# A change to a kernel

A Trainium2 kernel in raw Bass for eight cores. Each change is traced through the code before it is run; then its result is given, and at the end why.

## The inputs

From the reference program:

~~~python
D_MODEL = 1024
BATCH = 1
SEQ = 512
DEPTH = 1
NORM_EPS = 1e-6
RW_HEADS = 8
RW_HEAD_DIM = 64
RW_WIDTH = RW_HEADS * RW_HEAD_DIM
DECAY_LORA = 64
AAA_LORA = 64
GATE_LORA = 160
RW_GN_EPS = 64e-5
RW_SHIFT_WIDTH = 3 * RW_WIDTH + DECAY_LORA + AAA_LORA + GATE_LORA
MLA_HEADS = 8
QK_NOPE = 64
QK_ROPE = 32
V_DIM = 64
Q_LORA = 384
KV_LORA = 256
ROPE_BASE = 10000.0
Q_BLOCK = 128
ATTN_SCALE = 1.0 / math.sqrt(QK_NOPE + QK_ROPE)
IN_WIDTH = RW_SHIFT_WIDTH + Q_LORA + KV_LORA + QK_ROPE + 2 * D_MODEL
PEER_HEADS = 8
N_KEYS = 128
N_EXPERTS = N_KEYS * N_KEYS
PEER_TOPK = 16
D_QUERY = 256
TOKEN_BLOCK = 128
kernel_name = "hybrid_rwkv7_mla_peer_block"
~~~

The reference program's inputs, by name, type and shape, before any split over the cores:

~~~text
x: float32 [1, 512, 1024]
positions: int32 [1, 512]
norm1_w: float32 [1024]
w_in: float32 [1024, 4544]
rw_mu: float32 [1824]
rw_w0: float32 [512]
rw_w2: float32 [64, 512]
rw_a0: float32 [512]
rw_a2: float32 [64, 512]
rw_g2: float32 [160, 512]
rw_k_k: float32 [512]
rw_k_a: float32 [512]
rw_r_k: float32 [8, 64]
rw_ln_w: float32 [512]
rw_ln_b: float32 [512]
rw_w_o: float32 [512, 1024]
mla_q_norm_w: float32 [384]
mla_w_uq: float32 [384, 768]
mla_kv_norm_w: float32 [256]
mla_w_ukv: float32 [256, 1024]
mla_qn_nope_w: float32 [64]
mla_qn_pe_w: float32 [32]
mla_kn_nope_w: float32 [64]
mla_kn_pe_w: float32 [32]
mla_w_o: float32 [512, 1024]
w_out: float32 [1024, 1024]
norm2_w: float32 [1024]
peer_w_query: float32 [1024, 2048]
peer_sub_keys: float32 [8, 2, 128, 128]
peer_u: float32 [16384, 1024]
peer_v: float32 [16384, 1024]
~~~

## The kernel

This version passes the check below. Parts that the changes do not touch are left out, as marked.

~~~python
from contextlib import ExitStack
import numpy as np
import concourse.bass as bass
from concourse import mybir
F32 = mybir.dt.float32
F16 = mybir.dt.float16
I32 = mybir.dt.int32
U32 = mybir.dt.uint32
ALU = mybir.AluOpType
ACT = mybir.ActivationFunctionType
AX = mybir.AxisListType
NCORES = 8
P = 128
T = 512
# ... lines 15 to 18 left out
RT = RW // P
C = 64
NCH = T // C
NPR = NCH * RT
HALF = [slice(0, 64), slice(64, 128)]
GN_EPS = 64e-5
Q_LORA, KV_LORA, ROPE = 384, 256, 32
# ... lines 26 to 35 left out
OWN = slice(T - C, T)
# ... lines 37 to 51 left out
def constant_array():
# ... lines 53 to 61 left out
    half = ROPE // 2
# ... lines 63 to 82 left out
    def link(ins):
        n[0] += 1
        ins.then_inc(sem, 1)
        eng.wait_ge(sem, n[0])
    return link
def diagonal(bd, e):
    return bd[HALF[e], :, HALF[e]]
# ... lines 90 to 93 left out
def phase_trunk(nc, k, io):
    ps, own, small = k.ps, OWN, k.small
    fold, ident, ones, head_ones = map(k.const, ("fold_twice", "ident", "ones", "head_ones"))
    fold = fold[:, 0:C]
    head_of = head_ones[:, ::C]
    rope = slice(0, ROPE)
# ... lines 100 to 109 left out
    w2a2, narrow_w = k.view(26, [RW]), {"kpe": k.view(28, [KT, ROPE]), "gd1": k.view(31, [KT, ROPE])}
    raw_own, diff_own, sg, rk = k.view(30, [2, C + 2]), k.view(30 + 132 / 256, [C]), k.view(25, [2, C]), k.view(24, [RT, C])
    kp_own, keep = k.bonus, small[:, 96:100]
    key, v, kvd, kpe, qd = k.key, k.v, k.kvd, k.kpe, k.qd
# ... lines 114 to 117 left out
    bt, kt = k.view(162.25, [NPR, C]), k.view(178.25, [NPR, C])
    GR = 4
    GP = NPR // GR
    AakT, Kt = ([k.view(base + 2 * s, [GP, C]) for s in range(2)] for base in (64, 80))
    Vt = [k.view(88, [GP, C]), k.view(38, [GP, C])]
    ArkT, ArbT, Vt_last = k.view(20, [RT, C]), k.view(24, [RT, C]), k.view(50, [RT, C])
    KV, Bt, RV = k.view(90, [NPR, C]), k.view(114, [NPR, C]), k.view(130, [NPR, C])
    AabT, A_level = k.view(98, [NPR, C]), [k.view(kb, [NPR, C]) for kb in (8, 40, 106, 122, 154.25)]
    Tm, TmT, X = k.view(0, [NPR, C]), k.view(186.25, [NPR, C]), [k.view(138 + 2 * s, [GP, C]) for s in range(2)]
    ST, W, R, SA, tmp = *(k.view(52 + n, [RT, C]) for n in range(4)), k.view(44, [RT, C])
    K, V = k.view(162.25, [PAIRS, T]), k.view(170.25, [TT, HEADS * NOPE])
    down_sq, k_sq = k.view(122, [KVT, T]), [k.view(26, [T]), k.view(194.25, [T])]
    w_ukv, w_uqn, w_uqp = k.view(72, [KVT, 2 * HEADS * NOPE]), k.view(80, [QT, HEADS * NOPE]), k.view(86, [QT, HEADS * ROPE])
    qn, qn_sq, qn_sd, q_bd, qpe = (k.view(64 + kb, shape) for kb, shape in ((0, [PAIRS, C]), (1, [PAIRS, C]), (2, [PAIRS, C]), (3, [PAIRS, P]), (5, [HEADS, C])))
    q_down_sq, q_down_rstd = k.view(128, [QT, C]), k.view(25.5, [C])
    qpe_sq, qpe_sd, turned = (k.view(kb, [HEADS, C]) for kb in (142, 88, 48))
    kpe_sq, kpe_turned = k.view(126, [T]), k.view(48, [T])
    probs, probsT, diag = k.view(138, [2, T]), k.view(142, [2, TT, P]), k.view(45, [2, P])
    mask, oT = k.view(40, [T]), k.view(51, [RT, C])
    mx, nb, rs, ri = (small[:, 80 + 4 * n:84 + 4 * n] for n in range(4))
    y_state, y, dev, dev_sq, yn, yg = (k.view(kb, [RT, C]) for kb in (53, 44, 54, 46, 47, 36))
    y_sum, y_mean, y_var, y_sd, y_rstd = (small[:, 100 + 4 * n:104 + 4 * n] for n in range(5))
    gates, mla_part, rwkv_part, mixed, mixedT = k.view(32, [2, T]), k.view(38, [T]), k.view(138, [T]), k.view(140, [T]), k.view(142, [RT, P])
    xo = k.view(16, [KT, C])
    w_gate = [k.view(kb, [2 * D]) for kb in (56, 178.25, 98, 8, 72, 80, 106, 122)]
# ... lines 143 to 146 left out
    tile_dst = {"wa": wa, "kpe": kpe, "gd0": sg[:, 0], "gd1": sg[:, 1]}
# ... lines 148 to 151 left out
    for j in range(KVT):
        tile_dst[f"kv{j}"] = kvd[:, j]
# ... lines 154 to 169 left out
    def level_mask(name, rows, n):
        m = k.const(name)[rows]
        return m.unsqueeze(1).to_broadcast([m.shape[0], n, C])
    def group(x, g):
        return x[:, g * GP:(g + 1) * GP]
    def bank(n, rows=slice(0, P), cols=GP * C):
        return ps[rows, n, 0:cols].rearrange("p (n t) -> p n t", t=C)
# ... lines 177 to 183 stand in the diff
    with nc.Block() as block:
        S = lambda names: map(k.sem, names.split())
        x_ld, w_ld, gate_ld, w_out_ld = ([k.sem(f"{name}{s}") for s in range(n)] for name, n in (
            ("x_ld", KT // 2), ("w_ld", NRAW), ("gate_ld", KT), ("w_out_ld", KT // 2)))
        small_ld, lora_ld, ukv_ld, up_ld, mask_ld, w_b_ld, w_a_ld = S(
# ... lines 189 to 201 left out
        kK_done, V_done, bB_done, RV_done, KV_done, own_pairs_done = S(
            "kK_done V_done bB_done RV_done KV_done own_pairs_done")
        ak_out, K_out, Vt_out, ab_out, B_out, RV_out, KV_out, ark_out = S(
            "ak_out K_out Vt_out ab_out B_out RV_out KV_out ark_out")
        level_ready, t_out, tt_out, x_done, x_out, t_done, vlast_out = S(
            "level_ready t_out tt_out x_done x_out t_done vlast_out")
# ... lines 208 to 213 left out
        mla_pe, MLA_PE = k.sem("mla_pe"), in_order("down_sums kv_columns kpe_columns kpe_swap q_up qpe_up q_sums qpe_sums qpe_swap")
        mla_act, MLA_ACT = k.sem("mla_act"), in_order("kvd_squares qd_squares kpe_squares kvd_sd kpe_sd qd_sd q_out qpe_out k_sd q_sd qpe_sd")
        mla_dve, MLA_DVE = k.sem("mla_dve"), in_order("down_inverse kvd0 kvd1 qd0 qd1 qd2 kpe_normed kpe k_inverse q qpe_normed qpe")
# ... lines 217 to 220 left out
        def _(sp):
# ... lines 222 to 225 left out
            sp.dma_start(pos[rope], io["positions"].to_broadcast([ROPE, T])).then_inc(small_ld, 16)
            for n, name in enumerate(streamed):
# ... lines 228 to 230 left out
                if n == NRAW - 1:
                    sp.dma_start(w2a2[0:64], io["rw_w2"]).then_inc(lora_ld, 16)
                    sp.dma_start(w2a2[64:128], io["rw_a2"]).then_inc(lora_ld, 16)
                    sp.dma_start(narrow_w["kpe"], io["w_kpe"]).then_inc(lora_ld, 16)
# ... lines 235 to 243 left out
            sp.wait_ge(KV_done, GR)
            sp.dma_start(w_uqn, io["w_uq_nope"]).then_inc(up_ld, 16)
            sp.wait_ge(RV_done, GR)
# ... lines 247 to 256 left out
            sp.wait_ge(mla_pe, MLA_PE["qpe_up"])
# ... lines 258 to 260 left out
            for b in range(2):
                sp.dma_start(k.norm2_rows[HALF[b]], io["norm2_rows"][b:b + 1].to_broadcast([C, T])).then_inc(mask_ld, 16)
# ... lines 263 to 278 left out
            def query_load(l):
                for half in range(2):
                    sp.dma_start(k.w_q[l][half], io["w_q"][l, half]).then_inc(k.w_q_ld[l], 16)
# ... lines 282 to 295 left out
        def _(pe):
            def project(n):
# ... lines 298 to 302 left out
                for f in range(KT):
# ... lines 304 to 306 left out
                    for w, xs in ((w_hi, x_hi), (w_hi, x_lo), (w_lo, x_hi)):
                        last = pe.matmul(ps[0:m, 1 + n % NB, 0:cols.stop - cols.start], w[:, n % NPART, f, 0:m], xs[:, f, cols],
                                         start=f == 0 and w is w_hi and xs is x_hi, stop=f == KT - 1 and w is w_lo)
                last.then_inc(tile_done, 1)
            def columns_of(rows_, out):
                return pe.matmul(out, rows_.to_broadcast([P, out.shape[0]]), ident, start=True, stop=True)
# ... lines 313 to 318 left out
            for t in range(TT):
                last = columns_of(small[:, t:t + 1], ps[:, 7, t * P:(t + 1) * P])
            last.then_inc(rstd_done, 1)
            def down_sums():
                pe.wait_ge(mla_act, MLA_ACT["kpe_squares"])
# ... lines 324 to 327 left out
                for t in range(TT):
                    pe.matmul(ps[:, 7, TT + t:TT + t + 1], kpe_sq[rope, t * P:(t + 1) * P], ones[rope, 0:1], start=True, stop=True)
                for f in range(QT):
                    last = pe.matmul(ps[:, 7, C:2 * C], ones, q_down_sq[:, f], start=f == 0, stop=f == QT - 1)
                last.then_inc(mla_pe, 1)
# ... lines 333 to 349 stand in the diff
                    pe.wait_ge(lora_ld, 96)
                    pe.wait_ge(tw_ready, 1)
                    for j in range(RT):
                        pe.matmul(ps[:, 4 + j], w2a2[0:64, j * P:(j + 1) * P], wa[0:64], start=True, stop=True).then_inc(z_done, 1)
                if name == "k2":
# ... lines 355 to 364 left out
                if name == "r3":
                    pe.wait_ge(inv_ready, 1)
                    for j in range(RT):
                        for t in range(TT):
                            at_ = 8 + (t * RT + j) * 2
                            for e in range(2):
                                last = columns_of(small[:, at_ + e:at_ + e + 1], ps[HALF[e], 4 + j, t * P:(t + 1) * P])
# ... lines 372 to 379 left out
            pe.wait_ge(rk_ready, RT)
            pe.wait_ge(out_ready, NT - 1)
            pe.matmul(ps[:, 2, 0:RT * C], head_ones, rk.rearrange("p j t -> p (j t)"), start=True, stop=True).then_inc(rk_done, 1)
            def products(bank_, stationary, moving, n, s_at, m_at):
                for q in range(n):
# ... lines 385 to 390 stand in the diff
            pe.wait_ge(at_ready, RT)
            pe.wait_ge(kt_ready, 1)
            pe.wait_ge(rt_own_ready, 1)
            pe.wait_ge(bt_ready, 1)
            products(5, kt, k.rt, RT, LAST * RT, 0).then_inc(own_pairs_done, 1)
            products(6, bt, k.rt, RT, LAST * RT, 0).then_inc(own_pairs_done, 1)
            down_sums()
            pe.wait_ge(g_out, 1)
            pe.wait_ge(out_ready, NT)
            for g in range(GR):
# ... lines 401 to 422 stand in the diff
                if g:
# ... lines 424 to 434 stand in the diff
                    pe.wait_ge(V_done, GR)
                    pe.wait_ge(Vt_out, GR)
                    pe.wait_ge(RV_out, GR)
                if j >= 2:
                    pe.wait_ge(k_out, j - 1)
                for f in range(KVT):
                    last = pe.matmul(ps[:, 4 + j % 2], w_ukv[:, f, j * P:(j + 1) * P], kvd[:, f], start=f == 0, stop=f == KVT - 1)
# ... lines 442 to 449 left out
            def q_up():
# ... lines 451 to 455 left out
                last.then_inc(mla_pe, 1)
            def qpe_up():
                pe.wait_ge(k_out, PAIRS - 1)
                for h in range(HEADS):
                    for f in range(QT):
                        last = pe.matmul(ps[rope, 4, h * C:(h + 1) * C], w_uqp[:, f, h * ROPE:(h + 1) * ROPE], qd[:, f], start=f == 0, stop=f == QT - 1)
                last.then_inc(mla_pe, 1)
            def q_sums():
                pe.wait_ge(mla_act, MLA_ACT["q_out"])
                pe.matmul(ps[:, 7, 0:RT * C], head_ones, qn_sq.rearrange("p j t -> p (j t)"), start=True, stop=True).then_inc(mla_pe, 1)
                pe.wait_ge(mla_act, MLA_ACT["qpe_out"])
                pe.wait_ge(k_out, PAIRS)
                pe.matmul(ps[rope, 5], k.const("pe_ones")[rope], qpe_sq[rope].rearrange("p h t -> p (h t)"), start=True, stop=True).then_inc(mla_pe, 1)
            def k_columns(j):
                if j == 0:
                    pe.wait_ge(mla_dve, MLA_DVE["k_inverse"])
                    pe.wait_ge(mla_act, MLA_ACT["qpe_out"])
                if j >= 2:
                    pe.wait_ge(k_ready, j - 1)
                for t in range(TT):
                    at_ = 48 + (j * TT + t) * 2
                    for e in range(2):
                        last = columns_of(small[:, at_ + e:at_ + e + 1], ps[HALF[e], 4 + 2 * (j % 2), t * P:(t + 1) * P])
                last.then_inc(k_inv_done, 1)
            def qpe_swap():
                pe.wait_ge(mla_dve, MLA_DVE["qpe_normed"])
                pe.wait_ge(mla_act, MLA_ACT["qpe_sd"])
                pe.matmul(ps[rope, 7], k.const("rope_swap")[rope], qpe[rope].rearrange("p h t -> p (h t)"), start=True, stop=True).then_inc(mla_pe, 1)
            def v_tile(t):
                if t == 0:
                    pe.wait_ge(ukv_ld, 16)
                    pe.wait_ge(mla_dve, MLA_DVE["qd2"])
                    pe.wait_ge(KV_out, GR)
                elif t == 1:
                    pe.wait_ge(mla_dve, MLA_DVE["kpe"])
                else:
                    pe.wait_ge(v_out, t - 1)
                for f in range(KVT):
                    last = pe.matmul(ps[:, 6 + t % 2], kvd[:, f, t * P:(t + 1) * P], w_ukv[:, f, HEADS * NOPE:], start=f == 0, stop=f == KVT - 1)
# ... lines 495 to 512 left out
            def first_product(n):
# ... lines 514 to 521 left out
                products(n % 2, A_level[level], Tm, GP, g * GP, g * GP).then_inc(x_done, 1)
            def second_product(m):
                g = m % GR
                pe.wait_ge(x_out, m + 1)
                pe.wait_ge(tt_out, m + 1)
                if m >= NX + 2:
                    pe.wait_ge(tt_out, GR + m - 1)
                elif m >= 2:
                    pe.wait_ge(t_out, GR + m - 1)
# ... lines 531 to 536 stand in the diff
                    last = products(2 + m % 2, X[m % 2], TmT, GP, 0, g * GP)
                last.then_inc(t_done, 1)
            for n in range(NX + GR + LAG):
                if n < NX + GR:
                    first_product(n)
# ... lines 542 to 544 left out
            def gate_piece(n):
                f, side = divmod(n, 2)
# ... lines 547 to 550 left out
                if n == 1:
                    pe.wait_ge(mla_dve, MLA_DVE["qpe"])
                for b in range(2):
                    at_ = side * D + b * T
                    last = pe.matmul(ps[HALF[b], 6 + side], xo[:, f], w_gate[f][:, at_:at_ + T], start=f == 0, stop=f == KT - 1)
                last.then_inc(gate_done, 1)
            def scores(j):
                if j == 0:
                    pe.wait_ge(mla_dve, MLA_DVE["q"])
                    pe.wait_ge(k_ready, PAIRS)
                    pe.wait_ge(mla_dve, MLA_DVE["kpe"])
                    pe.wait_ge(mla_dve, MLA_DVE["qpe"])
# ... lines 563 to 565 left out
                pe.matmul(ps[:, 4], qpe[rope, 2 * j:2 * j + 2].rearrange("p h t -> p (h t)"), kpe[rope], start=False, stop=True).then_inc(s_scored, 1)
# ... lines 567 to 587 left out
            for c in range(NCH):
# ... lines 589 to 591 left out
                if c:
                    pe.wait_ge(s_out, c)
                    products(0, at, ST, RT, c * RT, 0).then_inc(r_done, 1)
                    gate_piece(next(pieces))
                    pe.wait_ge(r_out, c)
                products(1, TmT, R if c else RV, RT, c * RT, 0).then_inc(sa_done, 1)
# ... lines 598 to 601 left out
                if c < LAST:
# ... lines 603 to 605 left out
                    products(2, Bt, SA, RT, c * RT, 0).then_inc(s_done, 1)
# ... lines 607 to 612 left out
            pe.wait_ge(vlast_out, 1)
# ... lines 614 to 620 left out
            products(2, ArbT, SA, RT, 0, 0).then_inc(tail_pe, 1)
# ... lines 622 to 638 left out
            for half, bank_ in ((0, 5), (1, 0)):
                pe.wait_ge(tail_dve, TAIL_DVE[f"mixed{half}"])
# ... lines 641 to 658 left out
        def _(act):
            def split_hi(n):
# ... lines 661 to 670 left out
                act.activation(w_hi[:, n % NPART, :, 0:tile_m(name)], tile_raw(name), ACT.Copy, scale=SCALE).then_inc(w_hi_ready, 1)
# ... lines 672 to 678 left out
            act.activation(small[:, 4:8], ps[:, 0, 0:TT], ACT.Sqrt, scale=1.0 / D, bias=k.eps[:, 0:1]).then_inc(rt_ready, 1)
            for n in range(1, NPART - 1):
                split_hi(n)
            for n in range(KT):
                act.wait_ge(xn_ready, n + 1)
                act.activation(x_hi[:, n], xn[:, n], ACT.Copy).then_inc(hi_ready, 1)
            def beside(name):
# ... lines 686 to 688 left out
                if name == "k1":
                    act.wait_ge(lo_ready, KT // 2)
                    act.wait_ge(lo_pool_ready, KT // 2)
                    for j in range(RT):
                        act.wait_ge(z_done, j + 1)
                        act.activation(lw[:, j], ps[:, 4 + j], ACT.Sigmoid, bias=k.vec("rw_w0", j)).then_inc(sw_ready, 1)
                if name == "k2":
                    for j in range(RT):
                        act.wait_ge(za_done, j + 1)
                        act.activation(a[:, j], ps[:, 4 + j], ACT.Sigmoid, bias=k.vec("rw_a0", j)).then_inc(a_ready, 1)
# ... lines 699 to 701 left out
                if name == "k3":
                    act.wait_ge(mix_done, S_AT["k3"] + 1)
                    for j in range(RT):
                        act.activation(kk2[:, j], key[:, j], ACT.Square, scale=k.vec("rw_k_k", j)).then_inc(kk2_ready, 1)
# ... lines 706 to 712 left out
                if name == "r2":
                    act.activation(ex[:, :], ex[:, :], ACT.Exp).then_inc(ex_ready, 1)
                    act.wait_ge(ss_ready, 1)
                    act.activation(small[:, 8:40], small[:, 8:40], ACT.Sqrt).then_inc(norm_ready, 1)
                if name == "r1":
                    act.wait_ge(g_done, 1)
                    act.activation(k.g[:, :, :], own_view(0), ACT.Copy).then_inc(g_out, 1)
                if name == "v1":
                    act.wait_ge(kt_ready, 1)
                    act.wait_ge(bt_ready, 1)
                    act.activation(down_sq[:, :], kvd[:, :], ACT.Square).then_inc(mla_act, 1)
                if name == "q2":
                    act.wait_ge(out_ready, T_AT["q2"] + 1)
                    act.activation(q_down_sq[:, :], qd[:, :], ACT.Square).then_inc(mla_act, 1)
                    act.activation(kpe_sq[rope], kpe[rope], ACT.Square).then_inc(mla_act, 1)
                if name == "r3":
                    act.wait_ge(ang_ready, 2)
                    for table in (k.sin, k.cos):
                        act.activation(table[rope], table[rope], ACT.Sin).then_inc(rope_ready, 1)
            for n, name in enumerate(TILES):
# ... lines 733 to 737 left out
                if name not in shifted:
                    act.activation(tile_dst[name][0:m], out[:, 1:C + 1] if is_own(name) else out, ACT.Copy, scale=1 / SCALE).then_inc(out_ready, 1)
                elif is_own(name):
                    act.activation(raw_own[0:m, raw_slot[name], 0:C + 1], out[:, 0:C + 1], ACT.Copy, scale=1 / SCALE).then_inc(out_ready, 1)
                else:
                    act.activation(raw[raw_slot[name]][:, 1:T + 1], out, ACT.Copy, scale=1 / SCALE).then_inc(out_ready, 1)
                beside(name)
            act.wait_ge(mla_pe, MLA_PE["down_sums"])
            act.activation(small[:, 40:44], ps[:, 7, 0:TT], ACT.Sqrt, scale=1.0 / KV_LORA, bias=k.eps[:, 0:1]).then_inc(mla_act, 1)
            act.activation(small[:, 44:48], ps[:, 7, TT:2 * TT], ACT.Sqrt, scale=1.0 / ROPE, bias=k.eps[:, 0:1]).then_inc(mla_act, 1)
            act.activation(q_down_rstd, ps[:, 7, C:2 * C], ACT.Sqrt, scale=1.0 / Q_LORA, bias=k.eps[:, 0:1]).then_inc(mla_act, 1)
            for g in range(GR):
# ... lines 750 to 756 stand in the diff
                        act.wait_ge(KV_done, g - 1)
                    if first_bank and g == 0:
                        act.wait_ge(decay_ready, 1)
                        act.wait_ge(rt_own_ready, 1)
                    for half in (1, 0):
                        if half == 0:
# ... lines 763 to 771 stand in the diff
                    act.activation(V[:, t], ps[:, 6 + t % 2], ACT.Copy).then_inc(v_out, 1)
                if n in (2, 3, 5, 6):
                    j = (2, 3, 5, 6).index(n)
                    act.wait_ge(k_done, j + 1)
                    if j >= 2:
                        act.wait_ge(k_ss_done, j - 1)
                    act.activation(K[:, j], ps[:, 4 + j % 2], ACT.Copy)
                    act.activation(k_sq[j % 2], ps[:, 4 + j % 2], ACT.Square).then_inc(k_out, 1)
                if n == 7:
                    act.wait_ge(mla_pe, MLA_PE["q_up"])
                    act.activation(qn_sq[:, :], own_view(7), ACT.Square)
                    act.activation(qn[:, :], own_view(7), ACT.Copy).then_inc(mla_act, 1)
                if n == 8:
                    act.wait_ge(mla_pe, MLA_PE["qpe_up"])
                    heads = ps[rope, 4].rearrange("p (h t) -> p h t", t=C)
                    act.activation(qpe_sq[rope], heads, ACT.Square)
                    act.activation(qpe[rope], heads, ACT.Copy).then_inc(mla_act, 1)
                if n == 9:
                    act.wait_ge(k_ss_done, PAIRS)
                    act.activation(small[:, 48:80], ps[:, 6, 0:2 * TT * PAIRS], ACT.Sqrt, scale=1.0 / NOPE, bias=k.eps[:, 0:1]).then_inc(mla_act, 1)
                if n == 11:
                    act.wait_ge(mla_pe, MLA_PE["q_sums"])
                    act.activation(qn_sd[:, :], own_view(7), ACT.Sqrt, scale=1.0 / NOPE, bias=k.eps[:, 0:1]).then_inc(mla_act, 1)
                    act.wait_ge(mla_pe, MLA_PE["qpe_sums"])
                    act.activation(qpe_sd[rope], ps[rope, 5].rearrange("p (h t) -> p h t", t=C), ACT.Sqrt, bias=k.eps[rope, 0:1]).then_inc(mla_act, 1)
            for n in range(NX + GR + LAG):
                if n < NX + GR:
# ... lines 799 to 801 left out
                    act.activation(X[n % 2], bank(n % 2), ACT.Copy).then_inc(x_out, 1)
# ... lines 803 to 809 left out
            def turned_out(j):
# ... lines 811 to 813 left out
                act.activation(probsT[:, j % 2], ps[:, 5].rearrange("p (t c) -> p t c", c=P), ACT.Copy).then_inc(pt_out, 1)
            def heads_out(j):
                act.wait_ge(o_done, j + 1)
                act.activation(oT[:, j], ps[:, 3, 0:C], ACT.Copy).then_inc(o_out, 1)
            act.wait_ge(v_done, TT)
            act.activation(small[:, 126:127], k.eps[:, 0:1], ACT.Exp)
# ... lines 820 to 829 left out
            act.activation(y_state[:, :], own_view(5), ACT.Copy).then_inc(tail_act, 1)
# ... lines 831 to 835 left out
            act.activation(mixedT[:, 2:4], ps[:, 0, 0:2 * P].rearrange("p (i c) -> p i c", c=P), ACT.Copy).then_inc(tail_act, 1)
        @block.vector
        def _(dve):
# ... lines 839 to 859 left out
            dve.reciprocal(small[:, 0:4], small[:, 4:8]).then_inc(rinv_ready, 1)
# ... lines 861 to 863 left out
            for n in range(KT):
                dve.scalar_tensor_tensor(xn[:, n], x[:, n], k.vec("norm1_w", n), ps[:, 7], ALU.mult, ALU.mult).then_inc(xn_ready, 1)
# ... lines 866 to 870 left out
            def beside(name):
# ... lines 872 to 880 left out
                if name == "k3":
# ... lines 882 to 884 left out
                    for j in range(RT):
                        dve.tensor_scalar(a_mod[:, j], a[:, j], k.vec("rw_k_a", j), keep[:, j:j + 1], ALU.mult, ALU.add).then_inc(am_ready, 1)
                if name == "r2":
# ... lines 888 to 890 left out
                    dve.tensor_scalar(small[:, 8:40], ps[:, 4, 0:2 * TT * RT], 1e-24, None, ALU.max).then_inc(ss_ready, 1)
                    dve.wait_ge(norm_ready, 1)
                    dve.reciprocal(small[:, 8:40], small[:, 8:40]).then_inc(inv_ready, 1)
                if name == "r3":
                    dve.wait_ge(ex_in, 1)
                    for j in range(RT):
                        dve.wait_ge(inv_done, j + 1)
                        dve.scalar_tensor_tensor(kk[:, j], key[:, j], k.vec("rw_k_k", j), ps[:, 4 + j], ALU.mult, ALU.mult).then_inc(kk_ready, 1)
# ... lines 899 to 905 left out
                if name == "v1":
                    dve.wait_ge(an_ready, 1)
                    dve.tensor_tensor(by_unit(bt), by_chunk(kk), by_chunk(a_neg), ALU.mult).then_inc(bt_ready, 1)
# ... lines 909 to 911 left out
                if name == "q0":
                    dve.wait_ge(kp_ready, 1)
                    dve.wait_ge(mix_done, S_AT["r3"] + 1)
                    for j in range(RT):
                        dve.scalar_tensor_tensor(rk[:, j], k.r[:, j], k.vec("rw_r_k", j), kp_own[:, j], ALU.mult, ALU.mult).then_inc(rk_ready, 1)
                    dve.tensor_tensor(k.rt[:, :, :], k.r[:, :, :], ea[:, :, own], ALU.mult).then_inc(rt_own_ready, 1)
            def token_shift(name):
                m, s, n = tile_m(name), raw_slot[name], C if is_own(name) else T
                side = raw_own[0:m, s] if is_own(name) else raw[s]
# ... lines 921 to 924 left out
                dve.tensor_tensor(by, side[:, 0:n], side[:, 1:n + 1], ALU.subtract).then_inc(diff_ready, 1)
                dve.wait_ge(diff_ready, S_AT[name] + 1)
                dve.scalar_tensor_tensor(tile_dst[name][0:m], by, k.vec(*tile_mu[name])[0:m], side[:, 1:n + 1], ALU.mult, ALU.add).then_inc(mix_done, 1)
# ... lines 928 to 936 left out
            for n, dst in enumerate((ArkT, ArbT)):
                dve.wait_ge(own_pairs_done, n + 1)
                dve.tensor_tensor(dst, bank(5 + n, cols=RT * C), level_mask("upto", slice(0, P), RT), ALU.mult).then_inc(ark_out, 1)
            dve.wait_ge(mla_act, MLA_ACT["kpe_sd"])
            dve.reciprocal(small[:, 40:48], small[:, 40:48]).then_inc(mla_dve, 1)
            for g in range(GR):
                dve.wait_ge(kK_done, g + 1)
                if g >= 2:
                    dve.wait_ge(RV_done, g - 1)
                for half in range(2):
                    if half:
                        dve.wait_ge(K_out, 2 * g + 1)
                    dve.tensor_tensor(half_group(AakT[g % 2], 0, half), unit_part(0, half, 1), level_mask("strict", slice(0, P), GP // 2), ALU.mult).then_inc(ak_out, 1)
                dve.wait_ge(bB_done, g + 1)
                for half in range(2):
                    if half:
                        dve.wait_ge(B_out, 2 * g + 1)
                    dve.tensor_tensor(half_group(AabT, g, half), unit_part(2, half, 1), level_mask("strict", slice(0, P), GP // 2), ALU.mult).then_inc(ab_out, 1)
                dve.wait_ge(ab_out, 2 * g + 2)
                link(dve.tensor_tensor(group(TmT, g), group(AabT, g), level_mask("level1_t", slice(0, P), GP), ALU.mult))
                dve.tensor_tensor(group(TmT, g), group(TmT, g), fold.unsqueeze(1).to_broadcast([P, GP, C]), ALU.add).then_inc(tt_out, 1)
# ... lines 958 to 979 stand in the diff
                if n == 9:
                    dve.wait_ge(mla_act, MLA_ACT["k_sd"])
                    dve.reciprocal(small[:, 48:80], small[:, 48:80]).then_inc(mla_dve, 1)
                if n in (12, 13, 15, 16):
                    j = (12, 13, 15, 16).index(n)
                    dve.wait_ge(k_inv_done, j + 1)
                    dve.scalar_tensor_tensor(K[:, j], K[:, j], k.vec("kn_nope_w"), ps[:, 4 + 2 * (j % 2)], ALU.mult, ALU.mult).then_inc(k_ready, 1)
                if n == 11:
                    dve.wait_ge(mla_act, MLA_ACT["q_sd"])
                    link(dve.reciprocal(qn_sd[:, :], qn_sd[:, :]))
                    dve.wait_ge(q_zero, 1)
                    for e in range(2):
                        last = dve.scalar_tensor_tensor(diagonal(q_bd, e), qn[HALF[e]], k.vec("qn_nope_w")[HALF[e]], qn_sd[HALF[e]], ALU.mult, ALU.mult)
                    last.then_inc(mla_dve, 1)
                if n in (14, 17):
                    own_heads = slice((n - 14) // 3 * HEADS // 2, ((n - 14) // 3 + 1) * HEADS // 2)
                    dve.wait_ge(mla_act, MLA_ACT["qpe_sd"])
                    link(dve.reciprocal(qpe_sd[rope, own_heads], qpe_sd[rope, own_heads]))
                if n == 17:
                    dve.scalar_tensor_tensor(qpe[rope], qpe[rope], k.vec("qn_pe_w")[rope], qpe_sd[rope], ALU.mult, ALU.mult).then_inc(mla_dve, 1)
                if n == 20:
                    own_of = lambda table: table[rope, own].unsqueeze(1).to_broadcast([ROPE, HEADS, C])
                    dve.wait_ge(mla_pe, MLA_PE["qpe_swap"])
                    link(dve.tensor_tensor(turned[rope], ps[rope, 7].rearrange("p (h t) -> p h t", t=C), own_of(k.sin), ALU.mult))
                    link(dve.tensor_tensor(qpe[rope], qpe[rope], own_of(k.cos), ALU.mult))
                    dve.tensor_tensor(qpe[rope], qpe[rope], turned[rope], ALU.add).then_inc(mla_dve, 1)
            for n in range(NX + GR + LAG):
# ... lines 1007 to 1010 left out
                if 0 <= m < NX:
                    dve.tensor_tensor(group(Tm, g), bank(2 + m % 2), group(Tm, g), ALU.add).then_inc(t_out, 1)
                    dve.wait_ge(t_out, GR + m + 1)
                    dve.transpose(group(TmT, g).rearrange("p n t -> p (n t)"), group(Tm, g).rearrange("p n t -> p (n t)")).then_inc(tt_out, 1)
                if m >= NX:
                    dve.tensor_tensor(group(TmT, g), bank(2 + m % 2), group(TmT, g), ALU.add).then_inc(tt_out, 1)
# ... lines 1017 to 1024 left out
            def bottom(j):
# ... lines 1026 to 1029 left out
                dve.tensor_scalar(diag[:, j % 2], ident, ri[:, j:j + 1], None, ALU.mult).then_inc(diag_ready, 1)
            for c in range(NCH):
                now = slice(c * RT, (c + 1) * RT)
                if c:
                    dve.wait_ge(r_done, c)
                    dve.tensor_tensor(R, bank(0, cols=RT * C), RV[:, now], ALU.add).then_inc(r_out, 1)
# ... lines 1036 to 1040 left out
                dve.tensor_copy(SA, bank(1, cols=RT * C)).then_inc(sa_out, 1)
# ... lines 1042 to 1050 left out
                if c < LAST - 1:
                    dve.wait_ge(s_out, c + 1)
                    dve.tensor_tensor(W, ST, KV[:, (c + 1) * RT:(c + 2) * RT], ALU.add).then_inc(w_add, 1)
# ... lines 1054 to 1095 left out
        def _(pool):
# ... lines 1097 to 1104 left out
            for t, (table, quarter) in enumerate(((k.sin, 0.0), (k.cos, 0.25))):
# ... lines 1106 to 1115 left out
                pool.tensor_scalar(table[rope], table[rope], float(np.float32(3.1415925)), -float(np.float32(3.1415925)), ALU.min, ALU.max).then_inc(ang_ready, 1)
# ... lines 1117 to 1129 left out
            pool.tensor_tensor(by_unit(kt), by_chunk(key), by_chunk(k_neg), ALU.mult).then_inc(kt_ready, 1)
# ... lines 1131 to 1133 left out
            pool.wait_ge(mla_pe, MLA_PE["down_sums"])
            for g in range(GR):
                pool.wait_ge(ab_out, 2 * g + 2)
                for level, dst in zip(LEVELS[1:], A_level):
                    pool.tensor_tensor(group(dst, g), group(AabT, g), level_mask(f"level{level}_t", slice(0, P), GP), ALU.mult).then_inc(level_ready, 1)
            pool.wait_ge(RV_done, GR)
            pool.memset(q_bd[:, :], 0.0).then_inc(q_zero, 1)
            pool.wait_ge(q_zero, 1)
def phase_peer(nc, k, io):
# ... lines 1143 to 1159 left out
    ps = k.ps
    fold = k.const("fold_twice")[:, 0:C]
    iota = k.const("iota").unsqueeze(1).to_broadcast([P, TOPK, TOPK])
    with nc.Block() as block:
# ... lines 1164 to 1177 left out
        def _(pe):
            ident, fold_twice = k.const("ident"), k.const("fold_twice")
# ... lines 1180 to 1198 left out
            def scores(l):
# ... lines 1200 to 1202 left out
                for i in range(4):
                    half, side = divmod(i, 2)
                    last = pe.matmul(ps[HALF[half], 3 + l % 2, side * NK:(side + 1) * NK], qT[:, l % 2, i], k.subk[:, 4 * l + i], start=True, stop=True)
                last.then_inc(sc_done, 1)
            for half, bank in ((0, 0), (1, 4)):
                pe.wait_ge(hw_ready, half + 1)
# ... lines 1209 to 1242 left out
        def _(act):
# ... lines 1244 to 1247 left out
            act.activation(hwT[:, 2:4], ps[:, 4, 0:2 * P].rearrange("p (i c) -> p i c", c=P), ACT.Copy).then_inc(hT_out[1], 1)
            act.wait_ge(rstd_ready, 1)
            act.activation(hn, hw, ACT.Copy, scale=rstd).then_inc(hn_ready, 1)
# ... lines 1251 to 1376 left out
def laid_out(inputs):
    get = lambda n: np.asarray(inputs[n])
    half = ROPE // 2
# ... lines 1380 to 1401 left out
    for group, start, tiles in (("r", 0, RT), ("k", RW, RT), ("v", 2 * RW, RT), ("q", q_at, QT), ("kv", kv_at, KVT)):
# ... lines 1403 to 1427 left out
def build(nc, io):
    with ExitStack() as ctx:
# ... lines 1430 to 1433 left out
        k.small = ctx.enter_context(nc.sbuf_tensor("small", [P, P], F32))
        k.eps = ctx.enter_context(nc.sbuf_tensor("eps", [P, 2], F32))
        k.chunk_decay = ctx.enter_context(nc.sbuf_tensor("chunk_decay", [P, RT, NCH], F32))
        k.ps = ctx.enter_context(nc.psum_tensor("ps", [P, 8, 512], F32))
        def view(at_kb, shape, dtype=F32):
            words = int(np.prod(shape)) * mybir.dt.size(dtype) // 4
            at = int(at_kb * 256)
            a = arena[:, at:at + words]
            if dtype != F32:
                a = a.bitcast(dtype)
            if len(shape) > 1:
                names = "abcd"[:len(shape)]
                a = a.rearrange(f"p ({' '.join(names)}) -> p {' '.join(names)}", **dict(zip(names[1:], shape[1:])))
            return a
        k.view = view
# ... lines 1449 to 1452 left out
        k.kvd, k.kpe, k.key, k.v = view(32, [KVT, T]), view(36, [T]), view(40, [RT, T]), view(48, [RT, T])
        k.sin, k.cos = view(196.25, [T]), view(198.25, [T])
# ... lines 1455 to 1462 left out
        k.vec = lambda name, n=0: k.vecs[:, VEC_AT[name] + n:VEC_AT[name] + n + 1]
        k.const = lambda name: k.consts[:, CONST_AT[name][0]:sum(CONST_AT[name])]
# ... lines 1465 to 1485 left out
~~~

## The check

Each version is built for the chip and then run in the instruction-level simulator with its race detector on. The run must end, and the outputs must be finite and agree with the reference within bounds. A version can fail by a data race, a semaphore race, a deadlock, NaN or inf, wrong values, a read of memory that it has not written, or a refusal by the build. The simulator fills memory that was never written with NaN and refuses most reads of bytes that still belong to an earlier tile.

## Change 1, to the kernel above

~~~diff
--- before.py
+++ after.py
@@ -177,7 +177,13 @@
     def unit_part(first_bank, half, part_):
         return ps[:, first_bank + half].rearrange("p (n x t) -> p n x t", x=2, t=C)[:, :, part_]
     def half_group(x, g, half):
-        return x[:, g * GP + half * (GP // 2):g * GP + (half + 1) * (GP // 2)]
+        return x[:, g * GP + half:(g + 1) * GP:2]
+    def two_banks(n):
+        return ps[:, n:n + 2, 0:GP // 2 * C].rearrange("p b (i t) -> p b i t", t=C)
+    def by_parity(x):
+        return x.rearrange("p (i b) t -> p b i t", b=2)
+    def crossed(q, e):
+        return (q + e) % 2
     def own_view(n, at_=0):
         return ps[:, n, at_:at_ + RT * C].rearrange("p (j t) -> p j t", t=C)
     NX, LAG = (len(LEVELS) - 2) * GR, 2
@@ -333,17 +339,17 @@
             def kv_columns():
                 pe.wait_ge(mla_dve, MLA_DVE["down_inverse"])
                 for t in range(TT):
-                    last = columns_of(small[:, 40 + t:41 + t], ps[:, 7, t * P:(t + 1) * P])
+                    last = columns_of(small[:, 40 + t:41 + t], ps[:, 2, t * P:(t + 1) * P])
                 last.then_inc(mla_pe, 1)
             def kpe_columns():
                 pe.wait_ge(mla_dve, MLA_DVE["kvd1"])
                 for t in range(TT):
-                    last = columns_of(small[:, 44 + t:45 + t], ps[rope, 7, t * P:(t + 1) * P])
+                    last = columns_of(small[:, 44 + t:45 + t], ps[rope, 2, t * P:(t + 1) * P])
                 last.then_inc(mla_pe, 1)
             def kpe_swap():
                 pe.wait_ge(mla_dve, MLA_DVE["kpe_normed"])
                 pe.wait_ge(mla_act, MLA_ACT["qd_sd"])
-                pe.matmul(ps[rope, 7], k.const("rope_swap")[rope], kpe[rope], start=True, stop=True).then_inc(mla_pe, 1)
+                pe.matmul(ps[rope, 2], k.const("rope_swap")[rope], kpe[rope], start=True, stop=True).then_inc(mla_pe, 1)
             for n, name in enumerate(TILES):
                 project(n)
                 if name == "k1":
@@ -385,6 +391,12 @@
                     for e in range(2):
                         last = pe.matmul(ps[HALF[e], bank_, q * C:(q + 1) * C], stationary[HALF[e], s_at + q], moving[HALF[e], m_at + q], start=True, stop=True)
                 return last
+            def crossed_products(bank_, stationary, moving):
+                for q in range(GP):
+                    for e in range(2):
+                        o = crossed(q, e)
+                        last = pe.matmul(ps[HALF[e], bank_ + q % 2, q // 2 * C:(q // 2 + 1) * C], stationary[HALF[o], q], moving[HALF[o], q], start=True, stop=True)
+                return last
             def fold_and(n):
                 fold_word, step = int(FOLD_KB * 256), int((AT_KB - FOLD_KB) * 256) + n * C
                 return k.arena[:, fold_word:fold_word + 2 * step].rearrange("p (s x) -> p s x", s=2)[:, :, 0:C]
@@ -401,22 +413,27 @@
                 for side, first_bank, done_ in ((kt, 0, kK_done), (None, 4, V_done), (bt, 2, bB_done)):
                     if side is None:
                         if g:
-                            pe.wait_ge(Vt_out, g)
+                            pe.wait_ge(KV_out, g)
                         else:
                             pe.wait_ge(mix_done, len(shifted))
+                            pe.wait_ge(mla_act, MLA_ACT["qd_sd"])
+                            pe.wait_ge(ark_out, 2)
                         for q in range(GP):
                             chunk, j = divmod(g * GP + q, RT)
                             for e in range(2):
-                                last = pe.matmul(ps[HALF[e], 4, q * C:(q + 1) * C], v[HALF[e], j, chunk * C:(chunk + 1) * C], ident[HALF[e], HALF[e]], start=True, stop=True)
+                                last = pe.matmul(ps[HALF[crossed(q, e)], 6 + q % 2, q // 2 * C:(q // 2 + 1) * C], v[HALF[e], j, chunk * C:(chunk + 1) * C], ident[HALF[e], HALF[e]], start=True, stop=True)
                     else:
                         if g:
                             pe.wait_ge(ak_out if side is kt else ab_out, 2 * g)
                             pe.wait_ge(K_out if side is kt else B_out, 2 * g)
+                            if side is bt:
+                                pe.wait_ge(mla_dve, MLA_DVE[("kvd1", "kpe_normed", "kpe_normed")[g - 1]])
                         elif side is bt:
                             pe.wait_ge(ark_out, 1)
                         for q in range(GP):
                             for e in range(2):
-                                last = pe.matmul(ps[HALF[e], first_bank + q // 4, q % 4 * P:(q % 4 + 1) * P], side[HALF[e], g * GP + q], fold_and(g * GP + q)[HALF[e]], start=True, stop=True)
+                                o = crossed(q, e) if side is kt else e
+                                last = pe.matmul(ps[HALF[o], first_bank + q % 2, q // 2 * P:(q // 2 + 1) * P], side[HALF[e], g * GP + q], fold_and(g * GP + q)[HALF[e]], start=True, stop=True)
                     last.then_inc(done_, 1)
                 pe.wait_ge(ak_out, 2 * g + 2)
                 pe.wait_ge(Vt_out, g + 1)
@@ -424,11 +441,11 @@
                     pe.wait_ge(RV_out, g)
                 else:
                     pe.wait_ge(ark_out, 2)
-                products(5, AakT[g % 2], Vt[g % 2], GP, 0, 0).then_inc(RV_done, 1)
+                crossed_products(4, AakT[g % 2], Vt[g % 2]).then_inc(RV_done, 1)
                 pe.wait_ge(K_out, 2 * g + 2)
-                if g:
-                    pe.wait_ge(KV_out, g)
-                products(6, Kt[g % 2], Vt[g % 2], GP, 0, 0).then_inc(KV_done, 1)
+                crossed_products(6, Kt[g % 2], Vt[g % 2]).then_inc(KV_done, 1)
+                pe.wait_ge(ab_out, 2 * g + 2)
+                pe.wait_ge(B_out, 2 * g + 2)
                 (kv_columns, kpe_columns, kpe_swap, lambda: None)[g]()
             def k_pair(j):
                 if j == 0:
@@ -531,6 +548,7 @@
                 else:
                     pe.wait_ge(ab_out, 2 * GR)
                     pe.wait_ge(B_out, 2 * GR)
+                    pe.wait_ge(mla_dve, MLA_DVE["kpe"])
                 if m < NX:
                     last = products(2 + m % 2, TmT, X[m % 2], GP, g * GP, 0)
                 else:
@@ -750,7 +768,7 @@
                 act.wait_ge(V_done, g + 1)
                 if g >= 2:
                     act.wait_ge(KV_done, g - 1)
-                act.activation(Vt[g % 2], bank(4), ACT.Copy).then_inc(Vt_out, 1)
+                act.activation(by_parity(Vt[g % 2]), two_banks(6), ACT.Copy).then_inc(Vt_out, 1)
                 for first_bank, dst, at_, done_, theirs, ours in ((0, Kt[g % 2], 0, kK_done, ak_out, K_out), (2, Bt, g, bB_done, ab_out, B_out)):
                     act.wait_ge(done_, g + 1)
                     if first_bank == 0 and g >= 2:
@@ -763,9 +781,11 @@
                             act.wait_ge(theirs, 2 * g + 1)
                         act.activation(half_group(dst, at_, half), unit_part(first_bank, half, 0), ACT.Copy).then_inc(ours, 1)
                 act.wait_ge(KV_done, g + 1)
-                act.activation(group(KV, g), bank(6), ACT.Copy).then_inc(KV_out, 1)
+                act.activation(by_parity(group(KV, g)), two_banks(6), ACT.Copy).then_inc(KV_out, 1)
                 if g == GR - 1:
-                    act.activation(Vt_last[:, :], Vt[g % 2][:, GP - RT:], ACT.Copy).then_inc(vlast_out, 1)
+                    act.activation(Vt_last[:, ::2], Vt[g % 2][:, GP - RT::2], ACT.Copy)
+                    act.activation(Vt_last[HALF[0], 1::2], Vt[g % 2][HALF[1], GP - RT + 1::2], ACT.Copy)
+                    act.activation(Vt_last[HALF[1], 1::2], Vt[g % 2][HALF[0], GP - RT + 1::2], ACT.Copy).then_inc(vlast_out, 1)
             def beside_inverse(n):
                 for t in {1: (0, 1), 3: (2,), 4: (3,)}.get(n, ()):
                     act.wait_ge(v_done, t + 1)
@@ -958,22 +978,22 @@
                 dve.wait_ge(tt_out, g + 1)
                 dve.transpose(group(Tm, g).rearrange("p n t -> p (n t)"), group(TmT, g).rearrange("p n t -> p (n t)")).then_inc(t_out, 1)
                 dve.wait_ge(RV_done, g + 1)
-                dve.tensor_copy(group(RV, g), bank(5)).then_inc(RV_out, 1)
+                dve.tensor_copy(by_parity(group(RV, g)), two_banks(4)).then_inc(RV_out, 1)
                 if g == 0:
                     dve.wait_ge(mla_act, MLA_ACT["qd_sd"])
                     link(dve.reciprocal(q_down_rstd, q_down_rstd))
                     dve.wait_ge(mla_pe, MLA_PE["kv_columns"])
                     for f in range(KVT):
-                        dve.scalar_tensor_tensor(kvd[:, f], kvd[:, f], k.vec("mla_kv_norm_w", f), ps[:, 7], ALU.mult, ALU.mult).then_inc(mla_dve, 1)
+                        dve.scalar_tensor_tensor(kvd[:, f], kvd[:, f], k.vec("mla_kv_norm_w", f), ps[:, 2], ALU.mult, ALU.mult).then_inc(mla_dve, 1)
                     for f in range(QT):
                         dve.scalar_tensor_tensor(qd[:, f], qd[:, f], k.vec("mla_q_norm_w", f), q_down_rstd, ALU.mult, ALU.mult).then_inc(mla_dve, 1)
                 if g == 1:
                     dve.wait_ge(mla_pe, MLA_PE["kpe_columns"])
-                    dve.scalar_tensor_tensor(kpe[rope], kpe[rope], k.vec("kn_pe_w")[rope], ps[rope, 7], ALU.mult, ALU.mult).then_inc(mla_dve, 1)
+                    dve.scalar_tensor_tensor(kpe[rope], kpe[rope], k.vec("kn_pe_w")[rope], ps[rope, 2], ALU.mult, ALU.mult).then_inc(mla_dve, 1)
                 if g == GR - 1:
                     dve.wait_ge(mla_pe, MLA_PE["kpe_swap"])
                     dve.wait_ge(rope_ready, 2)
-                    link(dve.tensor_tensor(kpe_turned[rope], ps[rope, 7], k.sin[rope], ALU.mult))
+                    link(dve.tensor_tensor(kpe_turned[rope], ps[rope, 2], k.sin[rope], ALU.mult))
                     link(dve.tensor_tensor(kpe[rope], kpe[rope], k.cos[rope], ALU.mult))
                     dve.tensor_tensor(kpe[rope], kpe[rope], kpe_turned[rope], ALU.add).then_inc(mla_dve, 1)
             def beside_inverse(n):
~~~

### Trace

1. The diff, hunk by hunk.
   - Helpers: `half_group` now takes every second unit of a group. `two_banks`, `by_parity` and `crossed` are new.
   - `kv_columns`, `kpe_columns` and `kpe_swap` write PSUM bank 2 instead of bank 7.
   - `crossed_products` is new: output bank `bank_ + q % 2`, operand half `(q+e)%2`.
   - PE group loop: V goes to banks 6 and 7 after `KV_out` (g=0: `qd_sd`, `ark_out` 2). kt and bt put unit q in bank `first_bank + q % 2`, with kt crossed. bt gains a wait on `mla_dve`.
   - RV goes to banks 4 and 5, KV to 6 and 7. Waits on `ab_out` and `B_out` 2g+2 come before the MLA helper.
   - `second_product`: the first two trips also wait for `MLA_DVE["kpe"]`.
   - ACT: Vt and KV are read from two banks, and `Vt_last` is un-crossed by three copies.
   - DVE: RV is read from banks 4 and 5, and the kvd, kpe and kpe_turned reads move to bank 2.

2. Shapes: GP = 8 and C = 64. `two_banks(6)` is [128, 2, 4, 64]. `by_parity(Vt)` is also [128, 2, 4, 64], with unit 2i+b. V writes unit q to bank 6+q%2 at column block q//2, so q=0 gives bank 6 block 0, q=3 gives bank 7 block 1 and q=7 gives bank 7 block 3. These agree. `half_group(x, g, 1)` for g=3 is units 25, 27, 29, 31, four units matching `GP // 2` in the mask.

3. Are the heads paired correctly? For odd q, kt for head e lands in HALF[1-e], in both AakT and Kt, and V for head e also lands in HALF[1-e]. `crossed_products` for output e reads both operands from HALF[(q+e)%2], which holds head e, and writes HALF[e]. RV and KV are therefore uncrossed. bt keeps `o = e`, so AabT and Bt are unchanged in layout.

4. Do different row tiles meet in one bank and quadrant? In banks 0, 4 and 6 row half e feeds output half e. In banks 1, 5 and 7 row half 1-e feeds output half e. Within each bank every output half has one row tile, in V and in KV alike. The page on PSUM in the Trainium skill forbids simultaneous different row tiles on one bank and quadrant, and these loops contain no such pair.

5. `Vt_last`: `[:, ::2]` takes units 4 and 6. The two half copies take units 5 and 7 with halves exchanged. Four units are filled, and `vlast_out` is on the last of three copies on ACT's FIFO queue. The layout is the one the later uncrossed use expects.

6. Banks 6 and 7 at g=0. Bank 7 last held `down_sums`, read by ACT up to `qd_sd`. Bank 6 held the own pairs, read before `ark_out` 2. Both are waited for. KV at g follows `Vt_out` g+1, and V at g+1 follows `KV_out`. The last trip hands over to `v_tile`, which waits for `KV_out` GR. Closed.

7. Banks 4 and 5: RV at g=0 waits for `ark_out` 2, and later trips wait for `RV_out` g, which covers the one DVE copy of both banks. `k_pair` waits for `RV_out` GR.

8. Can the new waits form a cycle? At the end of g, PE waits for `ab_out` and `B_out` 2g+2, which DVE and ACT produce from `kK_done` and `bB_done` g+1, already sent. At g=1 the bt wait for `kvd1` needs DVE's g=0 tail, which needs `kv_columns`, issued at the end of PE's g=0. At g=2, `kpe_normed` comes from DVE's g=1 tail, fed by `kpe_columns`. At g=3 the wait is `kpe_normed` again, already met. No cycle.

9. Bank 2 lifetimes.
   - g=0: `kv_columns` writes. DVE reads in `kvd0` and `kvd1`. bt at g=1 waits for `kvd1`. Safe.
   - g=1: `kpe_columns` writes. DVE reads in `kpe_normed`. bt at g=2 waits for it. Safe.
   - g=2: `kpe_swap` writes `ps[rope, 2]`, all 512 columns on partitions 0-31. Its reader is `link(dve.tensor_tensor(kpe_turned[rope], ps[rope, 2], k.sin[rope], ALU.mult))`, under `if g == GR - 1`.

10. Does bt at g=3 wait for that read? The entry is `("kvd1", "kpe_normed", "kpe_normed")[2]`, that is `kpe_normed`, which DVE sent in its g=1 tail, before the swap. PE then writes `first_bank + q % 2` with first_bank 2. Units q = 0, 2, 4, 6 fill bank 2 columns 0-127, 128-255, 256-383 and 384-511, and e=0 covers partitions 0-63. Every word of the swap result is overwritten.

11. Could DVE read earlier? At g=3 it first runs `dve.wait_ge(bB_done, g + 1)`, value 4, and `dve.wait_ge(RV_done, g + 1)`, and only afterwards reaches the kpe block. bB_done 4 is sent by the matmuls that overwrite bank 2. The read therefore always follows the overwrite, on every schedule, and is ordered after it. `kpe_turned` becomes bt products times sin, finite but not the rotated key. The result is added into `kpe`, which `scores` multiplies with `qpe` for all heads, so attention is wrong.

12. Is that read also unordered with another engine? ACT reads bank 2 at g=3 for `Bt` half 0, ending in `B_out` 8. DVE has waited only for `B_out` 7, and RV_done 4 does not depend on `B_out` 8. Two engines reading one bank have no semaphore between them here. In time ACT's short copy starts after `ab_out` 7, while DVE still has a mask, an add, a transpose, RV and several normalising steps' waits to pass, so an actual overlap is unlikely. Whether the detector reports two unordered reads is not settled by the printed lines.

13. The remaining place: `second_product` writes banks 2 and 3 after `MLA_DVE["kpe"]`, so it cannot disturb the DVE read. That wait protects only the later write and not the bt write at g=3.

14. Weighing: the crossed layout, banks 4 to 7 and the waits hold. The loss of the `kpe_swap` result in bank 2 is certain on every schedule and ordered, so wrong finite values are the leading forecast. The unordered ACT and DVE reads of bank 2 at g=3 are a possible data race that would be reported earlier if such read pairs count.

Verdict before the run: it gives wrong values (chance of passing: 4 in 100).

### Result

The version failed with a data race.

~~~text
PsumBankConflict: PSUM bank conflict (core 0): DVE READ(ps) and the earlier Activation READ(ps) both use PSUM bank 2, partitions 0-31, and nothing orders them: the earlier instruction is Activation instruction #111 and engine DVE is only synchronized with Activation instructions through #110.
Prior Instruction I-2816 : ACT Activation wait:S[trunk_ab_out]>=7 out=[dt.float32@arena_set+30720:[[51328, 128], [128, 4], [1, 64]]] in=[dt.float32@ps_set+1024:[[4096, 128], [128, 4], [1, 64]], 0, 1, 0] func=ActivationFunctionType.Copy  update:S[trunk_B_out]++1
Current Instruction I-3265 : DVE TensorTensor wait:S[trunk_rope_ready]>=2 out=[dt.float32@arena_set+12288:[[51328, 32], [1, 512]]] in=[dt.float32@ps_set+1024:[[4096, 32], [1, 512]], dt.float32@arena_set+50240:[[51328, 32], [1, 512]]] op=AluOpType.mult  update:S[trunk_chain]++1
~~~

## Trying a fix

Step 12 names the reported pair: #111 is ACT's `Bt` copy ending in `B_out` 8, I-3265 DVE's `kpe_turned` read; steps 10 and 11 add the lost swap result. `kpe_swap` must follow both last readers of bank 2, so it moves to trip 3's helper, behind `ab_out` and `B_out` 8.

~~~diff
--- before.py
+++ after.py
@@ -447,5 +447,5 @@
                 pe.wait_ge(ab_out, 2 * g + 2)
                 pe.wait_ge(B_out, 2 * g + 2)
-                (kv_columns, kpe_columns, kpe_swap, lambda: None)[g]()
+                (kv_columns, kpe_columns, lambda: None, kpe_swap)[g]()
             def k_pair(j):
                 if j == 0:
~~~

DVE's `kpe_swap` wait now orders its read behind `B_out` 8 through PE, and no bt product follows the swap. The `mla_pe` order stays. No cycle arises: `ab_out` 8 precedes DVE's tail and `B_out` 8 needs nothing from it. `second_product` still waits for `kpe`. The remaining risk is a second fault, likely in left-out lines, that the stop at this report hid. Chance of passing: 88 in 100.

The patched version passed the check.

The pass bears out that the swap at the end of trip 3, behind `ab_out` and `B_out` 8, leaves no reported pair on bank 2 and gives values within bounds; the patched version was not run on a chip. The patch cures the fault. It gives up the swap's place beside trip 3's products. By the code, bt's wait for `"kpe_normed"` at g=3 repeats the one at g=2, as it did before the patch.

## Why change 1 failed

The page on PSUM in the Trainium skill decides it: two engines in one bank and quadrant at once collide, "reads against reads included". So a read needs an order against the other engine's reads too, not only against writes.

Before the change the swap used bank 7, which no product in that loop touched, so its reader could stand under `if g == GR - 1` beside the `Bt` copies.

A chip would be harmed: bt overwrites the swap result before DVE reads it, so `kpe` is wrong (not run). A collision would need the two reads to overlap in time.

The trace in hindsight. Step 12 had the exact pair and the missing semaphore, then discounted it: "an actual overlap is unlikely" and "Whether the detector reports two unordered reads is not settled". The PSUM page counts reads against reads as a collision, and the check fails on accesses that nothing orders, so timing could not excuse the pair.

Step 12 also gave DVE "several normalising steps' waits" at g=3. Those stand under `if g == 0` and `if g == 1`; at g=3 the only waits between the RV copy and the read are for `kpe_swap` and `rope_ready`.

Step 14 therefore ranked wrong values first, though the race is met during the run and the values are compared afterwards. The overwrite of steps 10 and 11 is real by the code, though not run to a comparison. The patched version has neither fault, since the swap is written after the last bt products and after both engines' last reads of them.

To carry over. When a result moves into a PSUM bank that a loop reuses, check that its reader runs before the next trip's writer and is ordered against every other engine's access to the same 32-partition quadrants of that bank, reads included. An unordered pair should not be discounted by estimated timing.
